# A change to a kernel

A Trainium2 kernel in Tile. Each change is traced through the code before it is run; then its result is given, and at the end why.

## The reference

~~~python
import math
import jax, jax.numpy as jnp
from jax import lax
import numpy as np
D_MODEL = 2048
BATCH = 1
SEQ = 512
DEPTH = 1
D_MIX = D_MODEL
D_A = D_MIX // 2
D_B = D_MIX - D_A
N_HEADS_A = 8
HD_A = D_A // N_HEADS_A
N_GROUPS_B = 8
CHUNK = 128
CONV_W = 3
EMB_DIM = 33
N_BANDS = (EMB_DIM - 1) // 2
FILTER_ORDER = 64
DECAY_TARGET = 1e-2
FAST_DECAY_PCT = 0.3
SLOW_DECAY_PCT = 1.5
D_FF = 5504
D_IN = 2 * D_A + 3 * D_B
EPS = 1e-6
kernel_name = "hybrid_sgu_hyena_convglu_encoder"
def rms_norm(x, g):
    xf = x.astype(jnp.float32)
    y = xf * lax.rsqrt(jnp.mean(xf * xf, axis=-1, keepdims=True) + EPS)
    return (y * g.astype(jnp.float32)).astype(x.dtype)
def dwconv3(x, w, b):
    xp = jnp.pad(x, ((0, 0), (1, 1), (0, 0)))
    return xp[:, :-2] * w[0] + xp[:, 1:-1] * w[1] + xp[:, 2:] * w[2] + b
def positional_features(L):
    t = jnp.linspace(0.0, 1.0, L, dtype=jnp.float32)[:, None]
    w = (2.0 * math.pi / L) * jnp.arange(L, dtype=jnp.float32)[:, None]
    f = jnp.linspace(1e-4, N_BANDS - 1, N_BANDS, dtype=jnp.float32)[None]
    z = jnp.concatenate([t, jnp.cos(f * w), -jnp.sin(f * w)], axis=-1)
    return z, t
def hyena_filter(L, w1, b1, w2, b2, w3, b3, freq, wout):
    f32 = jnp.float32
    z, t = positional_features(L)
    fr = freq.astype(f32)
    h = jnp.sin(fr * (z @ w1.astype(f32) + b1.astype(f32)))
    h = jnp.sin(fr * (h @ w2.astype(f32) + b2.astype(f32)))
    h = jnp.sin(fr * (h @ w3.astype(f32) + b3.astype(f32)))
    h = h @ wout.astype(f32)
    max_decay = math.log(DECAY_TARGET) / FAST_DECAY_PCT
    min_decay = math.log(DECAY_TARGET) / SLOW_DECAY_PCT
    deltas = jnp.abs(jnp.linspace(min_decay, max_decay, D_B, dtype=f32))
    window = jnp.exp(-t * jnp.concatenate([deltas, deltas])[None])
    h = h * window
    h_fwd, h_bwd = h[:, :D_B], h[:, D_B:]
    k = jnp.concatenate([h_fwd, jnp.zeros((1, D_B), f32), h_bwd[:0:-1]], axis=0)
    l1 = jnp.sum(jnp.abs(k), axis=0, keepdims=True)
    return k / (l1 + EPS)
def bidir_long_conv(v, k):
    L = v.shape[1]
    V = jnp.fft.rfft(v.astype(jnp.float32), n=2 * L, axis=1)
    K = jnp.fft.rfft(k, n=2 * L, axis=0)
    return jnp.fft.irfft(V * K[None], n=2 * L, axis=1)[:, :L]
def setup_inputs(seed: int = 0) -> dict:
    key = jax.random.key(seed)
    ks = jax.random.split(key, 32)
    def nrm(k, shape, scale):
        return jax.random.normal(k, shape, jnp.float32) * scale
    def gain(k, shape):
        return 1.0 + 0.02 * jax.random.normal(k, shape, jnp.float32)
    Dp = DEPTH
    return {
        "x": nrm(ks[0], (BATCH, SEQ, D_MODEL), 1.0),
        "norm1_g": gain(ks[1], (Dp, D_MODEL)),
        "w_in": nrm(ks[2], (Dp, D_MODEL, D_IN), D_MODEL ** -0.5),
        "sgu_norm_g": gain(ks[3], (Dp, D_A)),
        "sgu_w": nrm(ks[4], (Dp, N_HEADS_A, CHUNK, CHUNK), CHUNK ** -0.5),
        "sgu_b": gain(ks[5], (Dp, N_HEADS_A, CHUNK)),
        "hy_conv_w": nrm(ks[6], (Dp, CONV_W, 3 * D_B), CONV_W ** -0.5),
        "hy_conv_b": nrm(ks[7], (Dp, 3 * D_B), 0.02),
        "hy_f_w1": nrm(ks[8], (Dp, EMB_DIM, FILTER_ORDER), EMB_DIM ** -0.5),
        "hy_f_b1": nrm(ks[9], (Dp, FILTER_ORDER), 0.1),
        "hy_f_w2": nrm(ks[10], (Dp, FILTER_ORDER, FILTER_ORDER), FILTER_ORDER ** -0.5),
        "hy_f_b2": nrm(ks[11], (Dp, FILTER_ORDER), 0.1),
        "hy_f_w3": nrm(ks[12], (Dp, FILTER_ORDER, FILTER_ORDER), FILTER_ORDER ** -0.5),
        "hy_f_b3": nrm(ks[13], (Dp, FILTER_ORDER), 0.1),
        "hy_f_freq": gain(ks[14], (Dp, FILTER_ORDER)),
        "hy_f_wout": nrm(ks[15], (Dp, FILTER_ORDER, 2 * D_B), FILTER_ORDER ** -0.5),
        "hy_d_skip": nrm(ks[16], (Dp, D_B), 1.0),
        "outnorm_a_g": gain(ks[17], (Dp, D_A)),
        "outnorm_b_g": gain(ks[18], (Dp, D_B)),
        "w_out": nrm(ks[19], (Dp, D_MIX, D_MODEL), D_MIX ** -0.5),
        "norm2_g": gain(ks[20], (Dp, D_MODEL)),
        "ffn_w_up": nrm(ks[21], (Dp, D_MODEL, 2 * D_FF), D_MODEL ** -0.5),
        "ffn_dw_w": nrm(ks[22], (Dp, CONV_W, D_FF), CONV_W ** -0.5),
        "ffn_dw_b": nrm(ks[23], (Dp, D_FF), 0.02),
        "ffn_w_down": nrm(ks[24], (Dp, D_FF, D_MODEL), D_FF ** -0.5),
        "final_g": gain(ks[25], (D_MODEL,)),
    }
def reference(x, norm1_g, w_in, sgu_norm_g, sgu_w, sgu_b, hy_conv_w, hy_conv_b,
              hy_f_w1, hy_f_b1, hy_f_w2, hy_f_b2, hy_f_w3, hy_f_b3, hy_f_freq,
              hy_f_wout, hy_d_skip, outnorm_a_g, outnorm_b_g, w_out, norm2_g,
              ffn_w_up, ffn_dw_w, ffn_dw_b, ffn_w_down, final_g):
    B, L, _ = x.shape
    n_chunks = L // CHUNK
    for l in range(DEPTH):
        h = rms_norm(x, norm1_g[l])
        p = h @ w_in[l]
        a_u = p[..., :D_A]
        a_v = p[..., D_A:2 * D_A]
        b_in = p[..., 2 * D_A:]
        zu = jax.nn.gelu(a_u, approximate=False)
        zv = rms_norm(jax.nn.gelu(a_v, approximate=False), sgu_norm_g[l])
        zv = zv.reshape(B, n_chunks, CHUNK, N_HEADS_A, HD_A)
        s = jnp.einsum('hij,bcjhd->bcihd', sgu_w[l], zv)
        s = s + sgu_b[l].T[None, None, :, :, None]
        y_a = zu * s.reshape(B, L, D_A)
        b_c = dwconv3(b_in, hy_conv_w[l], hy_conv_b[l])
        bx0 = b_c[..., :D_B]
        bx1 = b_c[..., D_B:2 * D_B]
        bv = b_c[..., 2 * D_B:]
        k = hyena_filter(L, hy_f_w1[l], hy_f_b1[l], hy_f_w2[l], hy_f_b2[l],
                         hy_f_w3[l], hy_f_b3[l], hy_f_freq[l], hy_f_wout[l])
        u = bv * bx1
        yc = bidir_long_conv(u, k).astype(x.dtype) + u * hy_d_skip[l]
        y_b = bx0 * yc
        merged = jnp.concatenate([rms_norm(y_a, outnorm_a_g[l]),
                                  rms_norm(y_b, outnorm_b_g[l])], axis=-1)
        x = x + merged @ w_out[l]
        h = rms_norm(x, norm2_g[l])
        gv = h @ ffn_w_up[l]
        g = dwconv3(gv[..., :D_FF], ffn_dw_w[l], ffn_dw_b[l])
        val = gv[..., D_FF:]
        x = x + (jax.nn.gelu(g, approximate=False) * val) @ ffn_w_down[l]
    return rms_norm(x, final_g)
_first_inputs = setup_inputs
def setup_inputs(seed=0):
    import zlib
    import numpy as np
    out = dict(_first_inputs(seed))
    spreads = {}
    factors = {'sgu_norm_g': 7.714,
     'sgu_b': 7.231,
     'hy_conv_b': 2.989,
     'hy_f_b1': 7.845,
     'hy_f_b2': 7.543,
     'hy_f_b3': 5.288,
     'hy_f_freq': 8.0,
     'outnorm_a_g': 5.229,
     'outnorm_b_g': 5.114,
     'norm2_g': 4.725,
     'ffn_dw_b': 6.721,
     'final_g': 2.728}
    for name, (base, spread) in spreads.items():
        noise = np.random.default_rng([zlib.crc32(name.encode()), seed]).standard_normal(out[name].shape)
        drawn = base * np.exp(spread * noise) if base else spread * noise
        out[name] = __import__('jax').numpy.asarray(drawn.astype(out[name].dtype))
    for name, factor in factors.items():
        out[name] = (out[name] * factor).astype(out[name].dtype)
    return out
_narrow_inputs = setup_inputs
def setup_inputs(seed=0):
    out = dict(_narrow_inputs(seed))
    wider = {'sgu_norm_g': 4.72, 'sgu_b': 4.7, 'outnorm_a_g': 3.3, 'outnorm_b_g': 3.33, 'final_g': 3.07}
    for name, times in wider.items():
        mean = out[name].mean()
        out[name] = (mean + times * (out[name] - mean)).astype(out[name].dtype)
    return out
_drawn_inputs = setup_inputs
def setup_inputs(seed=0):
    import zlib
    import numpy as np
    out = dict(_drawn_inputs(seed))
    spreads = {}
    factors = {}
    for name, (base, spread) in spreads.items():
        noise = np.random.default_rng([zlib.crc32(name.encode()), seed]).standard_normal(out[name].shape)
        drawn = base * np.exp(spread * noise) if base else spread * noise
        out[name] = __import__('jax').numpy.asarray(drawn.astype(out[name].dtype))
    for name, factor in factors.items():
        out[name] = (out[name] * factor).astype(out[name].dtype)
    return out
~~~

## The kernel

This version passes the check below. Parts that the changes do not touch are left out, as marked.

~~~python
import math
from contextlib import ExitStack
from itertools import chain
import numpy as np
import concourse.bass as bass
import concourse.tile as tile
from concourse import mybir
from concourse.masks import make_identity
from concourse._compat import with_exitstack
F32 = mybir.dt.float32
F32R = mybir.dt.float32r
AF = mybir.ActivationFunctionType
ALU = mybir.AluOpType
P = 128
D = 2048
L = 512
NT = L // P
KD = D // P
DA = 1024
CB = 1024
DFF = 5504
# ... lines 22 to 26 left out
CC = 256
NCC = CB // CC
QUARTER = {0: ("11", 0, 0), 1: ("12", 0, 1), 2: ("22", 1, 1), 4: ("21", 1, 0)}
# ... lines 30 to 33 left out
KS = 8
# ... lines 35 to 41 left out
def encoder_kernel(ctx: ExitStack, tc: tile.TileContext, a: dict, out: bass.AP):
    nc = tc.nc
    ACT, DVE, POOL, PE, SP = nc.scalar, nc.vector, nc.gpsimd, nc.tensor, nc.sync
    def f32(ap):
        return ap.bitcast(F32)
    def pool(name, side=None, space=None, stack=None):
        kw = dict(name=name, bufs=1, reuse_waits="tile")
        if side:
            kw["side"] = side
        if space:
            kw["space"] = space
        return (stack or ctx).enter_context(tc.tile_pool(**kw))
    psum = pool("psum", space=bass.MemoryType.PSUM)
    def bank(name):
        return psum.tile([P, 512], F32, tag="mm", name=name, bufs=4)
    def sbank(name):
        return psum.tile([P, 512], F32, tag="sd", name=name, bufs=4)
    const = pool("const")
    wp = pool("wp")
    dram = pool("dram", space=bass.MemoryType.DRAM)
    w_in, w_out = a["w_in"][0], a["w_out"][0]
    w_up, w_dn = a["ffn_w_up"][0], a["ffn_w_down"][0]
    groups = [(j, min(4, NFF - j)) for j in range(0, NFF, 4)]
    last = len(groups) - 1
    plan = []
    def plan_proj(src, c0, nf):
        plan.extend((src, k0, 2, c0, nf * P) for k0 in range(0, KD, 2))
    ffn_order = []
    for gi in range(len(groups)):
# ... lines 71 to 77 stand in the diff
            ffn_order += U
            for n, r in zip(((0, 2, 3, 2), (2, 2, 1, 2), (1, 2, 1, 3))[2 if half and gi == last else half], R):
                ffn_order += [r] + S[:n]
                S = S[n:]
    ffn_order += [("L", k0, q) for q in range(4) for k0 in range(0, groups[last][1], 2)]
    for c0 in (0, 512, DA, DA + 512):
        plan_proj(w_in, c0, 4)
    for g in range(2):
        plan_proj(w_in, 3 * CB + g * 512, 4)
        plan_proj(w_in, 4 * CB + g * 512, 4)
    for g in range(2):
        plan_proj(w_in, 2 * CB + g * 512, 4)
    for half in range(2):
        for q in range(4):
            plan.extend((w_out, half * 8 + k0, 2, q * 512, 512) for k0 in range(0, 8, 2))
    for e in ffn_order:
        if e[0] == "R":
            _, kind, gi, k0 = e
            j0, nf = groups[gi]
            plan.append((w_up, k0, 2, (0 if kind == "gate" else DFF) + j0 * P, nf * P))
        else:
            plan.append(e)
    raws, split_units = {}, {}
    st_ = {"dma": 0, "pre": 0, "split": 0, "use": 0}
    def load_raw(key):
        src, k0, nk, c0, n = key
        raw = wp.tile([P, 2, 512], F32, tag="raw", name="raw", bufs=3)
        rows = src[k0 * P : (k0 + nk) * P, c0 : c0 + n].rearrange("(k p) c -> p k c", p=P)
        if st_["dma"] == 0:
            for k in range(nk):
                SP.dma_start(raw[:, k : k + 1, :n], rows[:, k : k + 1, :])
        else:
            SP.dma_start(raw[:, :nk, :n], rows)
        return raw
    def exact_pair(hi, lo, src, eng=DVE):
        ACT.copy(hi, src)
        eng.tensor_tensor(lo, src, f32(hi), ALU.subtract)
# ... lines 115 to 117 left out
    def load(i):
        e = plan[i]
        if e[0] in ("S", "U"):
            key, u = e[:3], e[3]
            if u in QUARTER:
                name, ks, dh = QUARTER[u]
                raw = special["raw"]()
                if e[0] == "S":
                    j0, q = groups[e[1]][0], e[2] + 2 * dh
                    rows = w_dn[j0 * P : (j0 + 4) * P, q * 512 : (q + 1) * 512]
                    SP.dma_start(raw, rows.rearrange("(k s p) c -> p s k c", s=2, p=P)[:, ks])
                else:
                    j0, nf = groups[e[2]]
                    c0 = (0 if e[1] == "gate" else DFF) + (j0 + 2 * dh) * P
                    n = min(2, nf - 2 * dh) * P
                    rows = w_up[: KS * P, c0 : c0 + n].rearrange("(j s p) c -> p s j c", s=2, p=P)[:, ks]
                    r4 = by_four(raw)
                    if n < 256:
                        POOL.memset(r4[:, :, n:], 0.0)
                    SP.dma_start(r4[:, :, :n], rows)
                sraws[key, name] = raw
        elif e[0] == "L":
            _, k0, q = e
            raws[i] = load_raw((w_dn, groups[last][0] + k0, min(2, groups[last][1] - k0), q * 512, 512))
# ... lines 142 to 147 left out
    def prepare_to(n):
        while st_["pre"] < min(n, len(plan)):
            i = st_["pre"]
            dma_to(i + 1)
            if plan[i][0] in ("S", "U"):
# ... lines 153 to 158 left out
    def split_to(n):
        while st_["split"] < min(n, len(plan)):
            i = st_["split"]
            prepare_to(i + 1)
            raw = raws.pop(i)
            if plan[i][0] == "L":
                hi, lo, nk = special["last"](*plan[i][1:])
                exact_pair(hi, lo, raw[:, :nk, :])
            else:
                nk, n_ = (2, 512) if plan[i][0] in ("S", "U") else (plan[i][2], plan[i][4])
                hi = wp.tile([P, 2, 512], F32R, tag="hi", name="hi", bufs=3)
                lo = wp.tile([P, 2, 512], F32R, tag="lo", name="lo", bufs=3)
                if i == 0:
                    for k in range(nk):
                        exact_pair(hi[:, k, :n_], lo[:, k, :n_], raw[:, k, :n_])
                else:
                    exact_pair(hi[:, :nk, :n_], lo[:, :nk, :n_], raw[:, :nk, :n_])
            split_units[i] = (hi, lo)
            st_["split"] += 1
    def next_unit(key, between=None):
        i = st_["use"]
        if isinstance(key[0], str):
            assert plan[i] == key, (i, key, plan[i])
        else:
            assert plan[i][1:] == key[1:] and plan[i][0] is key[0], (i, key)
        prepare_to(i + 3)
        if between:
            between()
        split_to(i + 3)
        dma_to(i + 4)
        st_["use"] += 1
        return split_units.pop(i)
    def drain(gen):
        for _ in gen:
# ... lines 193 to 202 left out
    hH = Apool.tile([P, KD, L], F32R, name="hH")
    hL = Apool.tile([P, KD, L], F32R, name="hL")
# ... lines 205 to 207 left out
    cols1 = const.tile([P, KD + 4], F32, name="cols1")
    ACT.dma_start(cols1, a["cols"][:, : KD + 4])
    fcol = cols1[:, KD:]
# ... lines 211 to 216 left out
    xq = [xpool.tile([P, 4, L], F32, tag="xq", name="xq", bufs=4) for _ in range(4)]
    def load_x(k, n):
        SP.dma_start(xq[k // 4][:, k % 4 : k % 4 + n, :], a["xT"][:, k : k + n, :])
# ... lines 220 to 242 left out
    def rsqrt(r, ss, n):
        DVE.tensor_scalar(r, ss, 1.0 / n, EPS, ALU.mult, ALU.add)
        POOL.tensor_tensor(r, r, nhalf.broadcast_to(list(r.shape)), ALU.pow)
    def rms_col(acc, n, name):
        nt = acc.shape[-1] // P
        o = sbank("mc")
# ... lines 249 to 253 left out
    def row_of(r, name, nt=NT):
        o = sbank("mr")
# ... lines 256 to 258 left out
        ACT.copy(row[:, : nt * P], o[:, : nt * P])
        return row
    def square_into(acc, src, tmp, first, eng=None):
        if first:
            ACT.activation(acc, src, AF.Square)
        else:
            ACT.activation(tmp, src, AF.Square)
            (eng or POOL).tensor_tensor(acc, acc, tmp, ALU.add)
    def split_scaled(h, l, src, g):
        ACT.activation(h, src, AF.Copy, scale=g)
        DVE.scalar_tensor_tensor(l, src, g, f32(h), ALU.mult, ALU.subtract)
# ... lines 270 to 274 left out
    def load_xn(n):
        for i in range(len(xn), n):
            xn.append(xpool.tile([P, D // 2], F32, tag="xn", name="xn", bufs=2))
# ... lines 278 to 283 left out
    khat_d = dram.tile([NCC, P, 4 * 2 * CC], F32, name="khat_d")
# ... lines 285 to 293 left out
    def mlp_mm(i):
        hp = sbank("hp")
# ... lines 296 to 299 left out
    def mlp_sin(hp, i):
        n_ = hp.shape[0]
        s = fm.tile([P, L], F32, tag="s", name="s", bufs=1)[:n_, :]
        DVE.tensor_scalar(s, hp, fcol[:n_, i : i + 1], fcol[:n_, 3:4], ALU.add, ALU.mult)
        n = fm.tile([P, L], F32, tag="n", name="n", bufs=1)[:n_, :]
        DVE.tensor_scalar(n, s, 1.0 / TWO_PI, MAGIC, ALU.mult, ALU.add)
        DVE.tensor_scalar(n, n, MAGIC, None, ALU.subtract)
        for c in (C1, C2, C3):
            DVE.scalar_tensor_tensor(s, n, -c, s, ALU.mult, ALU.add)
# ... lines 309 to 311 left out
        hcur.append(h)
    h3 = fm.tile([P, L], F32R, name="h3")
    h0 = fm.tile([P, P], F32R, name="h0")
    def mlp_out():
        h = hcur[-1]
        t = fm.tile([P, L], F32R, name="h3t")
        ACT.copy(t, h)
        ACT.copy(h3[:FO, :], h[:FO, :])
        DVE.tensor_tensor(h3[FO:, :], h[FO:, :], f32(t[FO:, :]), ALU.subtract)
        DVE.tensor_copy(h0, f32(h3[:, :P]))
        DVE.tensor_scalar(h0[:, 0:1], f32(h0[:, 0:1]), 0.0, None, ALU.mult)
    def load_pair(H, Lo, raw, src, eng=ACT):
        eng.dma_start(raw, src)
        return lambda: exact_pair(H, Lo, raw)
    def forward_mm(cs, tab, rH, rL):
        Hs, Ls = tab
        res = []
        for half in range(2):
            o = sbank("fw")
            ov = o.rearrange("p (m c) -> p m c", m=2)
            for m in range(2):
                r = 2 * half + m
                mm3(ov[:, m, :], Hs[:, r, cs, :], Ls[:, r, cs, :], rH[:, r, :], rL[:, r, :], True, True)
            res.append(o)
        return res
    def butterfly(G, U, T):
        DVE.tensor_tensor(G[:, 0, :, 0, :], U[:, :, 0, :], U[:, :, 1, :], ALU.add)
        DVE.tensor_tensor(G[:, 1, :, 0, :], U[:, :, 0, :], U[:, :, 1, :], ALU.subtract)
        DVE.tensor_tensor(G[:, 0, 0, 1, :], T[:, 0, 0, :], T[:, 1, 1, :], ALU.subtract)
        DVE.tensor_tensor(G[:, 0, 1, 1, :], T[:, 1, 0, :], T[:, 0, 1, :], ALU.add)
        DVE.tensor_tensor(G[:, 1, 0, 1, :], T[:, 0, 0, :], T[:, 1, 1, :], ALU.add)
# ... lines 343 to 345 left out
    tab_pair = load_pair(tabH, tabL, fm.tile([P, 4, 2, P], F32, name="traw"), a["fwd"], SP)
    SP.dma_start(cols, a["cols"])
    def filter_pieces(tab):
# ... lines 349 to 360 left out
        def norm(c, ab):
            lp = sbank("lp")
# ... lines 363 to 365 left out
            DVE.tensor_scalar(rr, lp[:, 0:2], EPS, None, ALU.add)
            DVE.reciprocal(rr, rr)
            DVE.tensor_scalar(rr, rr, 1.0 / 512.0, None, ALU.mult)
# ... lines 369 to 374 left out
        for c in range(NCC):
            hh = []
            for d in range(2):
                h = fp.tile([P, NT, CC], F32, tag=f"h{d}", name=f"h{d}", bufs=1)
                for half in range(2):
                    o = sbank("fh")
                    ov = o.rearrange("p (m c) -> p m c", m=2)
                    for m in range(2):
                        tt = half * 2 + m
# ... lines 384 to 386 left out
                    hs = slice(half * 2, half * 2 + 2)
                    DVE.tensor_tensor(h[:, hs, :], ov, win[:, hs, :], ALU.mult)
                hh.append(h)
# ... lines 390 to 394 left out
            U = fp.tile([P, 2, 2, CC], F32, tag="U", name="U", bufs=1)
            T = fp.tile([P, 2, 2, CC], F32, tag="T", name="T", bufs=1)
# ... lines 397 to 453 left out
    def projA(src, c0, nf, done, rhs=None):
        ps = four("pa", nf) if rhs else [bank("pa") for _ in range(nf)]
        for k0 in range(0, KD, 2):
            hi, lo = next_unit((src, k0, 2, c0, nf * P))
            for kk in range(2):
                k = k0 + kk
                bh, bl = rhs(k) if rhs else (hH[:, k, :], hL[:, k, :])
                for f in range(nf):
                    fs_ = slice(f * P, (f + 1) * P)
# ... lines 463 to 483 left out
    def projB(g):
        ps = [bank("pv") for _ in range(NT)]
        for k0 in range(0, KD, 2):
            hi, lo = next_unit((w_in, k0, 2, DA + g * 512, 512))
# ... lines 488 to 622 left out
    def sgu_pieces():
        rv = const.tile([P, NT], F32, name="rv")
        DVE.tensor_tensor(rv, ssv[:, :, 0], ssv[:, :, 1], ALU.add)
        rsqrt(rv, rv, DA)
        acc_a = const.tile([P, L], F32, tag="acc", name="acc_a", bufs=1)
        def zsplit(h):
# ... lines 629 to 633 left out
            for t in range(NT):
                DVE.scalar_tensor_tensor(
                    zL[:, t, :], zs[t], rv[:, t : t + 1], f32(zH[:, t, :]), ALU.mult, ALU.subtract
# ... lines 637 to 642 left out
        for h in range(NH):
            if h + 1 < NH:
                z.append(zsplit(h + 1))
            zH, zL = z[h]
            obs = []
            for half in range(2):
                o = sbank("sg")
                for j in range(2):
                    t = half * 2 + j
                    dst = o[:, j * 256 : (j + 1) * 256]
                    PE.matmul(dst, zH[:, t, :], w2[:, h, :, :], start=True, stop=False)
                    PE.matmul(dst, zL[:, t, :], w2[:, h, :, :], start=False, stop=True)
                obs.append(o.rearrange("p (t w i) -> p t w i", t=2, w=2))
            st = mp.tile([P, NT, P], F32, tag="t0", name="st", bufs=3)
            for half in range(2):
                tl = mp.tile([P, 2, P], F32, tag="tl", name="tl", bufs=2)
                ACT.copy(tl, obs[half][:, :, 1, :])
                DVE.tensor_tensor(st[:, half * 2 : half * 2 + 2, :], obs[half][:, :, 0, :], tl, ALU.add)
            sbb = sb[:, h, :].unsqueeze(1).broadcast_to([P, NT, P])
            DVE.scalar_tensor_tensor(st, st, col("sgu", h), sbb, ALU.mult, ALU.add)
            ya = au[h]
            POOL.tensor_tensor(ya, ya, st.rearrange("p t i -> p (t i)"), ALU.mult)
# ... lines 665 to 672 left out
        for h in range(NH):
            ya = mp.tile([P, L], F32, tag="t0", name="yan", bufs=3)
            DVE.tensor_tensor(ya, au[h], ra, ALU.mult)
            H = yp.tile([P, L], F32R, tag="yh", name="yh", bufs=8)
            Lo = yl("ylo", F32R)
            split_scaled(H, Lo, ya, col("oa", h))
            yh.append(H)
            ya_l.append(Lo)
# ... lines 681 to 700 left out
    for H, Lo, src in (
# ... lines 702 to 704 left out
    ):
        split = load_pair(H, Lo, wp.tile(list(H.shape), F32, tag="raw", name="raw", bufs=3), src)
# ... lines 707 to 714 left out
    kp = pool("keep", side="right", stack=keep)
    xas = [kp.tile([P, 4, L], F32, tag=f"xa{i}", name=f"xa{i}", bufs=1) for i in range(2)]
    xbs = [kp.tile([P, 2, L], F32, tag="xb", name="xb", bufs=4) for i in range(4)]
# ... lines 718 to 720 left out
    dp = pool("long", side="right", stack=ds_)
    tab = (tabH, tabL)
    def out_group(half, q, ys, done):
        ps = [(sbank if half and q % 2 else bank)("po") for _ in range(4)]
        for k0 in range(0, 8, 2):
            hi, lo = next_unit((w_out, half * 8 + k0, 2, q * 512, 512))
            for kk in range(2):
                k = k0 + kk
                for f in range(4):
                    fs_ = slice(f * P, (f + 1) * P)
                    mm3(ps[f], hi[:, kk, fs_], lo[:, kk, fs_], *ys(k), k == 0, k == 7)
# ... lines 732 to 734 left out
    def done_a(q, ps):
        for f, o in enumerate(ps):
            ACT.copy(xa(4 * q + f), o)
    def quad(tag):
        return dp.tile([P, 2, 2, CC], F32, tag=tag, name=tag, bufs=1)
    def flat(ap):
        return ap.rearrange("p m c -> p (m c)")
    def spl(name):
        return dp.tile([P, 4, CC], F32R, tag="spl", name=name, bufs=4)
# ... lines 744 to 746 left out
    def load_kh(c):
        kh = dp.tile([P, 2, 2, 2 * CC], F32, tag="kh", name="kh", bufs=1)
        SP.dma_start(kh.rearrange("p i s c -> p (i s c)"), khat_d[c])
        conv[c] = {"kh": kh}
    def turn(c):
        H, Lo = spl("uH"), spl("uL")
        for i in range(2):
            o = sbank("ut")
# ... lines 755 to 757 left out
            cs = slice(i * P, (i + 1) * P)
            exact_pair(H[:, :, cs], Lo[:, :, cs], ov)
        conv[c]["u"] = (H, Lo)
    def forward(c):
        conv[c]["b"] = [forward_mm(cs, tab, *conv[c]["u"]) for cs in range(2)]
    def products(c):
        bs = conv[c].pop("b")
        G = dp.tile([P, 2, 2, 2, CC], F32, tag="G", name="G", bufs=1)
        U, T = quad("U"), quad("T")
        for cs in range(2):
            ACT.copy(flat(G[:, 1, cs]), bs[cs][1])
        for cs in range(2):
            DVE.tensor_tensor(flat(U[:, cs]), bs[cs][0], flat(G[:, 1, cs]), ALU.add)
            DVE.tensor_tensor(flat(T[:, cs]), bs[cs][0], flat(G[:, 1, cs]), ALU.subtract)
        butterfly(G, U, T)
        conv[c]["G"] = (G, U, T)
    def products2(c):
        (G, U, T), kh = conv[c].pop("G"), conv[c]["kh"]
# ... lines 776 to 778 left out
        p1, p2 = (t.rearrange("p i m c -> p i (m c)") for t in (U, T))
        DVE.tensor_tensor(p1, vr, kr, ALU.mult)
        DVE.tensor_tensor(p2, vi, ki, ALU.mult)
        DVE.tensor_tensor(vr, vr, ki, ALU.mult)
        DVE.tensor_tensor(vi, vi, kr, ALU.mult)
        DVE.tensor_tensor(p1, p1, p2, ALU.subtract)
        DVE.tensor_tensor(vr, vr, vi, ALU.add)
        conv[c]["Y"] = (G, U, T)
    def spectra(c, par):
        G, U, T = conv[c]["Y"]
        r0, r1_, i0, i1 = flat(U[:, 0]), flat(U[:, 1]), flat(G[:, 0, 0]), flat(G[:, 1, 0])
        S, op = ((T, ALU.add), (U, ALU.subtract))[par]
        H, Lo = spl("sH"), spl("sL")
        DVE.tensor_tensor(flat(S[:, 0]), r0, r1_, op)
        DVE.tensor_tensor(flat(S[:, 1]), i0, i1, op)
        exact_pair(H, Lo, S.rearrange("p s m c -> p (s m) c"))
        conv[c].setdefault("inv", []).append((H, Lo))
    def inverse(c, par):
        if par == 0:
            conv[c]["o"] = [sbank("iv") for _ in range(2)]
        sH, sL = conv[c]["inv"][par]
        for i in range(2):
            cs = slice(i * P, (i + 1) * P)
            o = conv[c]["o"][i].rearrange("p (q e m) -> p e q m", q=2, e=2)
            for n in range(4):
                mm3(
                    o[:, par],
                    sH[:, n, cs], sL[:, n, cs], invH[:, par * 4 + n, :], invL[:, par * 4 + n, :],
                    n == 0, n == 3,
                )
    def finish(c):
        Dt, St = quad("T"), quad("U")
        for i in range(2):
# ... lines 812 to 814 left out
            DVE.scalar_tensor_tensor(du, conv[c]["o"][i], rl1[:, ct : ct + 1], du, ALU.mult, ALU.add)
            DVE.tensor_tensor(du, du, x0[ct], ALU.mult)
            H, Lo = ut("ybH", F32R), xt("ybL", F32R)
            g = col("ob", ct)
            ACT.activation(pairs(H), eo(du), AF.Copy, scale=g)
            DVE.scalar_tensor_tensor(pairs(Lo), eo(du), g, f32(pairs(H)), ALU.mult, ALU.subtract)
            yb[ct] = (H, Lo)
            if ct == 0:
                ACT.activation(pairs(acc_b), eo(du), AF.Square)
            else:
                sq = flat(St[:, i])
                ACT.activation(pairs(sq), eo(du), AF.Square)
                DVE.tensor_tensor(acc_b, acc_b, sq, ALU.add)
        conv.pop(c)
# ... lines 829 to 856 left out
    def h2_tiles(pl, q):
        return pl.tile([P, 4, L], F32R, name=f"h2H{q}"), pl.tile([P, 4, L], F32R, name=f"h2L{q}")
    h2 = []
    def done_b(q, ps):
        ts_ = []
        for f, o in enumerate(ps):
            t = bo.tile([P, L], F32, tag="ev", name="tb", bufs=4)
            DVE.tensor_tensor(t, o, rbs[0], ALU.mult)
            ts_.append(t)
        for f, t in enumerate(ts_):
            x_ = xa(4 * q + f)
            POOL.tensor_tensor(t, t, res[q][:, f, :], ALU.add)
            DVE.tensor_tensor(x_, x_, t, ALU.add)
    res = []
    def load_res():
        q = len(res)
        t = bo.tile([P, 4, L], F32, tag="res", name="res", bufs=1)
        SP.dma_start(t, a["xT"][:, 4 * q : 4 * q + 4, :])
        res.append(t)
    def seven(v, H, Lo, s1):
        v = v.rearrange("p (k s) l -> p s k l", s=2)
        a11, a12, a21, a22 = (v[:, s, :, h * 256 : (h + 1) * 256] for h in range(2) for s in range(2))
        def hi(u, src):
            ACT.copy(H[:, u], src)
        def lo(u, src):
            DVE.tensor_tensor(Lo[:, u], src, f32(H[:, u]), ALU.subtract)
        def first():
            for u, src in ((0, a11), (4, a12), (6, a22)):
                hi(u, src)
            DVE.tensor_tensor(s1, a21, a22, ALU.add)
            DVE.tensor_tensor(a21, a11, a21, ALU.subtract)
            lo(0, a11)
        def second():
            hi(1, s1)
            hi(5, a21)
            for u, src in ((4, a12), (6, a22), (1, s1), (5, a21)):
                lo(u, src)
        def third():
            DVE.tensor_tensor(s1, s1, a11, ALU.subtract)
            hi(3, s1)
            DVE.tensor_tensor(a12, a12, s1, ALU.subtract)
            hi(2, a12)
            lo(3, s1)
            lo(2, a12)
        return [first, second, third]
    def by_two(t):
        return t.rearrange("p (k l) -> p k l", k=2)
# ... lines 904 to 906 left out
    def squares(q, new):
        if not ss2s:
            ss2s.append(const.tile([P, L], F32, tag="acc", name="ss2", bufs=1))
        for k in range(4 * q, 4 * q + 4):
            square_into(ss2s[0], xa(k), new(), k == 0)
    def norm2(q, hq, s1, new):
        if q < 2:
            for f in range(4):
                ACT.activation(hq[:, f, :], xa(4 * q + f), AF.Copy, scale=col("norm2", 4 * q + f))
            steps = seven(hq, *hc[q], s1)
        else:
            H, Lo = h2[q]
            steps = [
                lambda k=k: split_scaled(H[:, k % 4, :], Lo[:, k % 4, :], xa(k), col("norm2", k))
                for k in range(4 * q, 4 * q + 4)
            ]
        return steps + [lambda: squares(q, new)]
    ybk = lambda k: yb[k]
    main = chain(*[out_group(1, q, ybk, done_b) for q in range(4)])
    pos = [0]
    go_to(1)
    spectra(NCC - 1, 1)
    go_to(2)
    inverse(NCC - 1, 0)
    go_to(3)
    inverse(NCC - 1, 1)
    finish(NCC - 1)
    ds_.close()
    ts_k.close()
    bo = pool("bo", stack=left)
# ... lines 937 to 943 stand in the diff
    go_to(7)
    rbs.append(row_of(rbc[0], "rbb"))
# ... lines 946 to 960 stand in the diff
        step()
    go_to(32)
    left.close()
    A3 = pool("A3", side="right", stack=a2s)
    h2.append(h2_tiles(A3, 3))
    hc.append(hc_tiles(A3, 1))
    fst = ExitStack()
    ff = pool("ffn", stack=fst)
# ... lines 969 to 979 stand in the diff
    def hk(k):
        H, Lo = h2[k // 4]
        return H[:, k % 4, :], Lo[:, k % 4, :]
    def turn_x(k):
        o = sbank("xt")
# ... lines 985 to 991 stand in the diff
            k0 = k % 4 - (n - 1)
            for t in range(NT):
                SP.dma_start(
                    xd[q, t].rearrange("p (k c) -> p k c", k=4)[:, k0 : k0 + n], w[:, :, t * P : (t + 1) * P]
                )
    ps_of, begun = {}, set()
    gg, sums = {}, {}
    tmp = []
    def conv_pieces(gi):
        j0, nf = groups[gi]
        g = gg[gi]
        def times(f):
            DVE.tensor_tensor(g[:, f, :], g[:, f, :], r2[0], ALU.mult)
        def conv(f):
            w0, w1, w2_, b = (col(*n(j0 + f)) for n in fw)
            e, d = g[:, f, :], tmp[f % 2]
            ACT.activation(d, e, AF.Identity, bias=b, scale=w1)
            if f + 1 < nf:
                times(f + 1)
            DVE.scalar_tensor_tensor(d[:, 1:L], e[:, : L - 1], w0, d[:, 1:L], ALU.mult, ALU.add)
            DVE.scalar_tensor_tensor(d[:, : L - 1], e[:, 1:L], w2_, d[:, : L - 1], ALU.mult, ALU.add)
            ACT.activation(e, d, AF.Gelu)
            POOL.tensor_tensor(e, e, r2[0], ALU.mult)
        def start():
            times(0)
            conv(0)
        return [start] + [lambda f=f: conv(f) for f in range(1, nf)]
    def gate_out(gi):
        gg[gi] = kp.tile([P, 4, L], F32, tag="xa0", name="gg", bufs=1)
        sm = sums.pop(("gate", gi))
        for f, o in enumerate(ps_of.pop(("gate", gi))):
            DVE.tensor_tensor(gg[gi][:, f, :], sm[:, f, :], o, ALU.add)
        pieces.extend(conv_pieces(gi))
    def value_out(gi):
        while pieces:
            piece()
        g, sm = gg[gi], sums.pop(("value", gi))
        for f, o in enumerate(ps_of.pop(("value", gi))):
            DVE.tensor_tensor(sm[:, f, :], sm[:, f, :], o, ALU.add)
# ... lines 1031 to 1037 stand in the diff
            sets[gi] = (H, Lo)
            pieces.extend(seven(gg.pop(gi), H, Lo, by_two(tmp[0])))
    def banks_of(kind, gi):
        if (kind, gi) not in ps_of:
            ps_of[kind, gi] = [bank("pa") for _ in range(groups[gi][1])]
        return ps_of[kind, gi]
    def fresh(*bank_):
        new = bank_ not in begun
        begun.add(bank_)
        return new
    def outlet(kind, gi, done):
        if done:
            posts.append(lambda: (gate_out if kind == "gate" else value_out)(gi))
    def regular(e, hook=None):
        _, kind, gi, k0 = e
        j0, nf = groups[gi]
        hi, lo = next_unit((w_up, k0, 2, (0 if kind == "gate" else DFF) + j0 * P, nf * P), flush)
        ps = banks_of(kind, gi)
        end = gi > 0 or kind == "value"
        for kk in range(2):
            k = k0 + kk
            for f in range(nf):
                fs_ = slice(f * P, (f + 1) * P)
                bh, bl = hk(k)
                mm3(ps[f], hi[:, kk, fs_], lo[:, kk, fs_], bh, bl, fresh(kind, gi, f), end and k == KD - 1, True)
            if hook:
                hook(k)
        outlet(kind, gi, end and k0 == KD - 2)
    def upper(e):
        _, kind, gi, u = e
        nf = groups[gi][1]
        hi, lo = (by_four(w) for w in next_unit(e, flush))
        ps = banks_of(kind, gi)
        if u == 0:
            sums[kind, gi] = kp.tile([P, 4, L], F32, tag="xa1", name="sums", bufs=1)
        sm = sums[kind, gi]
        n2 = nf - 2
        first, second = slice(0, 256), slice(256, 512)
        if u in (0, 1):
            chains[kind, "ab"[u]] = by_two(sbank("u" + "ab"[u]))
        for f in range(2):
            if f >= n2 and u in (1, 2, 5):
                continue
            if u in (0, 3, 5, 1):
                o, new = chains[kind, "b" if u == 1 else "a"][:, f, :], u < 2 and f == 0
            else:
                f_ = f + 2 * (u == 2)
                o, new = ps[f_][:, (first, second)[u == 6]], fresh(kind, gi, f_)
            for j in range(4):
                cs = slice(f * P, (f + 1) * P)
                H, Lo = hc[j // 2]
                end = j == 3
                mm3(o, hi[:, j, cs], lo[:, j, cs], H[:, u, j % 2, :], Lo[:, u, j % 2, :], new and j == 0, end, True)
        def out_0():
            ACT.copy(sm[:, :2, first], chains[kind, "a"])
        def out_3():
            x_ = sm[:, 2:nf, first]
            ACT.copy(x_, chains[kind, "a"][:, :n2])
            DVE.tensor_tensor(x_, x_, chains[kind, "b"][:, :n2], ALU.add)
        def out_5():
            ACT.copy(sm[:, :2, second], chains[kind, "a"])
            DVE.tensor_tensor(sm[:, 2:nf, second], sm[:, :n2, second], chains[kind, "b"][:, :n2], ALU.add)
        if u in (0, 3, 5):
            posts.append((out_0, out_3, out_5)[(0, 3, 5).index(u)])
# ... lines 1102 to 1123 stand in the diff
            for k in range(2):
                mm3(
# ... lines 1126 to 1132 stand in the diff
        n = k - KS
        if n == 0:
# ... lines 1135 to 1141 stand in the diff
            rows.append(rms_col(ss2s[0], D, "r2c"))
        elif n == 6:
# ... lines 1144 to 1151 stand in the diff
        if e[0] == "S":
# ... lines 1153 to 1161 stand in the diff
    tail = ExitStack()
    lp_ = pool("last", side="right", stack=tail)
    j0, nf = groups[last]
    lH = lp_.tile([P, nf, D], F32R, name="lH")
    lL = lp_.tile([P, nf, D], F32R, name="lL")
    aH = lp_.tile([P, nf, L], F32R, name="laH")
    aL = lp_.tile([P, nf, L], F32R, name="laL")
    ssf = const.tile([P, NT, 4], F32, name="ssf")
    grow = lp_.tile([P, D], F32, name="grow")
    SP.dma_start(grow, a["final_g"].partition_broadcast(P))
    def last_pair(k0, q):
        nk = min(2, nf - k0)
        cs = slice(q * 512, (q + 1) * 512)
        return lH[:, k0 : k0 + nk, cs], lL[:, k0 : k0 + nk, cs], nk
    special["last"] = last_pair
    def last_operands():
        while pieces:
            piece()
        g = gg.pop(last)
        for f in range(nf):
            exact_pair(aH[:, f, :], aL[:, f, :], g[:, f, :])
    fin = {}
    def load_fin(t, q):
        if t not in fin:
            pl, tag = ((lp_, "fin0"), (lp_, "fin1"), (kp, "xa1"), (kp, "xa0"))[t]
            w = pl.tile([P, 4, L], F32, tag=tag, name="fin", bufs=1)
            fin[t] = [w[:, i, :] for i in range(4)]
        SP.dma_start(fin[t][q], xd[q, t])
    for e in units:
# ... lines 1191 to 1193 left out
        if e == ("S", last - 1, 1, 4):
            last_operands()
    def last_out(t, q):
        o = ps_of.pop(("last", t, q))
        x_ = fin[t][q]
        DVE.tensor_tensor(x_, x_, o, ALU.add)
        ACT.activation(tmp[q % 2], x_, AF.Square, accum_out=ssf[:, t, q : q + 1])
        if (t, q) != (NT - 1, 3):
            DVE.tensor_tensor(x_, x_, grow[:, q * 512 : (q + 1) * 512], ALU.mult)
    def last_mm(t, q, k):
        if k == 0:
            ps_of["last", t, q] = (sbank if (q + t) % 2 else bank)("pl")
        cs = slice(q * 512, (q + 1) * 512)
        ts_ = slice(t * P, (t + 1) * P)
        mm3(ps_of["last", t, q], aH[:, k, ts_], aL[:, k, ts_], lH[:, k, cs], lL[:, k, cs], k == 0, k == nf - 1)
    def leave(t):
        r = const.tile([P, NT], F32, tag="rc", name="r3", bufs=3)
        DVE.tensor_reduce(r[:, 1:2], ssf[:, t, :], mybir.AxisListType.X, ALU.add)
        rsqrt(r[:, 0:1], r[:, 1:2], D)
        for q in range(4):
            x_ = fin[t][q]
            if q == 3 and t == NT - 1:
                DVE.scalar_tensor_tensor(x_, x_, r[:, 0:1], grow[:, 3 * 512 :], ALU.mult, ALU.mult)
            elif q == 1 or q == 2:
                ACT.activation(x_, x_, AF.Copy, scale=r[:, 0:1])
            else:
                DVE.tensor_scalar(x_, x_, r[:, 0:1], None, ALU.mult)
        for q in (0, 1, 3, 2):
            SP.dma_start(out[t * P : (t + 1) * P, q * 512 : (q + 1) * 512], fin[t][q])
# ... lines 1223 to 1225 left out
    for q in range(4):
        for k0 in range(0, nf, 2):
            next_unit(("L", k0, q), flush)
# ... lines 1229 to 1233 left out
        posts.extend(lambda t=t, q=q: last_out(t, q) for t in range(2))
    for t in range(2, NT):
        for q in range(4):
            for k in range(nf):
                last_mm(t, q, k)
            flush()
            if q < 2 and t == 2:
                leave(q)
            elif t == 3 and q == 1:
# ... lines 1243 to 1248 left out
def shape_constants():
# ... lines 1250 to 1257 left out
    lo, hi = math.log(1e-2) / 1.5, math.log(1e-2) / 0.3
    deltas = np.abs(np.linspace(lo, hi, CB, dtype=np.float32))
# ... lines 1260 to 1270 left out
_VECS = [
    ("norm1", "norm1_g"), ("norm2", "norm2_g"), ("sgu", "sgu_norm_g"), ("oa", "outnorm_a_g"),
# ... lines 1273 to 1275 left out
_SIZES = {
    "norm1": D, "norm2": D, "sgu": DA, "oa": DA, "ob": CB, "dskip": CB, "cb": 3 * CB, "cw": 9 * CB,
# ... lines 1278 to 1281 left out
for _n, _ in _VECS:
# ... lines 1283 to 1287 left out
def laid_out(inputs, zT):
# ... lines 1289 to 1291 left out
    g["xT"] = np.ascontiguousarray(x.T.reshape(KD, P, L).transpose(1, 0, 2))
    cols = [np.asarray(inputs[n]).reshape(-1, P).T for _, n in _VECS]
# ... lines 1294 to 1301 left out
def kernel(**inputs):
# ... lines 1303 to 1307 left out
    given = laid_out(inputs, tables.pop("zT"))
    given.update(tables)
    for name, v in given.items():
        arrays[f"in_{name}"] = v
        aps[name] = nc.dram_tensor(f"in_{name}", v.shape, mybir.dt.from_np(v.dtype), kind="ExternalInput").ap()
    out = nc.dram_tensor("out_0", (L, D), F32, kind="ExternalOutput").ap()
# ... lines 1314 to 1317 left out
~~~

## The check

Each version is built for the chip and then run in the instruction-level simulator with its race detector on. The run must end, and the outputs must be finite and agree with the reference within bounds. A version can fail by a data race, a semaphore race, a deadlock, NaN or inf, wrong values, a read of memory that it has not written, or a refusal by the build. The simulator fills memory that was never written with NaN and refuses most reads of bytes that still belong to an earlier tile. Tile gives a tile its slot at its first write; tiles of one tag take their slots in the order in which the code first writes them, while other ready work may be reordered; a deadlock over slots is found when the kernel is built. The race detector takes semaphore waits and drains, with what follows from them, as order. Queue order serves between TensorE's matmuls and transposes, except in the row-tile case below; on another engine it does not order a compute instruction's write after an earlier compute instruction's read, whatever the distance. It also counts as data races, when nothing orders them, two engines on one PSUM bank and 32-partition quadrant, reads included; two matmuls from different row tiles of one tiling mode into one bank and quadrant; and two Pool instructions in which different Q7 cores both read or both write the same 16 partitions, the cores being counted from each operand's start partition. A wait on an engine's compute instruction covers its earlier compute instructions. Most reads of SBUF or PSUM bytes last written under another tensor's name are refused, padding included.

## Change 1, to the kernel above

~~~diff
--- before.py
+++ after.py
@@ -71,7 +71,7 @@
         for half, kind in enumerate(("gate", "value")):
             R = [("R", kind, gi, k0) for k0 in range(KS, KD, 2)]
             U = [("U", kind, gi, u) for u in range(7)]
-            S = [("S", gi - 1, half, u) for u in range(7)] if gi else []
+            S = [("S", gi - 1, half, u) for u in (0, 1, 2, 3, 5, 4, 6)] if gi else []
             if gi == 0:
                 ffn_order += U + R if half else R + U
                 continue
@@ -937,7 +937,7 @@
     a2s = ExitStack()
     A2 = pool("A2", side="right", stack=a2s)
     hc.append(hc_tiles(A2, 0))
-    h2.extend((None, None))
+    hq0 = A2.tile([P, 4, L], F32, tag="q2", name="hq0", bufs=1)
     load_res()
     go_to(5)
     rbc.append(rms_col(acc_b, 1024, "rbc"))
@@ -946,15 +946,14 @@
     def new_ev():
         return bo.tile([P, L], F32, tag="ev", name="sq2", bufs=4)
     go_to(10)
-    hq0 = bo.tile([P, 4, L], F32, tag="res", name="hq0", bufs=1)
+    load_res()
     for n, step in enumerate(norm2(0, hq0, by_two(new_ev()), new_ev)):
         step()
         go_to(11 + n)
-    load_res()
+    h2.extend((None, None, (A2.tile([P, 4, L], F32R, tag="q2", name="h2H2", bufs=1), A2.tile([P, 4, L], F32R, name="h2L2"))))
     go_to(18)
     load_res()
     squares(1, new_ev)
-    h2.append(h2_tiles(A2, 2))
     go_to(26)
     load_res()
     for step in norm2(2, None, None, new_ev):
@@ -969,11 +968,14 @@
     fw = (lambda i: ("fw", i), lambda i: ("fw", NFF + i), lambda i: ("fw", 2 * NFF + i), lambda i: ("fb", i))
     r2, sets = [], {}
     xd = dram.tile([4, NT, P, 512], F32, name="xd")
+    shared = dram.tile([2, 2, P, 512], F32, name="shared")
     special["raw"] = lambda: kp.tile([P, 2, 512], F32, tag="xb", name="sraw", bufs=4)
-    posts, pieces = [], []
+    posts, later, pieces = [], [], []
     def flush():
         while posts:
             posts.pop(0)()
+        posts.extend(later)
+        later.clear()
     def piece():
         if pieces:
             pieces.pop(0)()
@@ -985,7 +987,10 @@
         q, x_ = k // 4, xa(k)
         for t in range(NT):
             PE.transpose(o[:, t * P : (t + 1) * P], x_[:, t * P : (t + 1) * P], ident)
-        ACT.copy(x_, o)
+        if k % 3:
+            ACT.copy(x_, o)
+        else:
+            DVE.tensor_copy(x_, o)
         w = xas[q] if k < 8 else xbs[k // 2 - 4]
         n = w.shape[1]
         if k % n == n - 1:
@@ -1031,7 +1036,7 @@
         nf = groups[gi][1]
         for f in range(0, nf, 2):
             fs_ = slice(f, min(f + 2, nf))
-            DVE.tensor_tensor(g[:, fs_, :], g[:, fs_, :], sm[:, fs_, :], ALU.mult)
+            later.append(lambda fs_=fs_: DVE.tensor_tensor(g[:, fs_, :], g[:, fs_, :], sm[:, fs_, :], ALU.mult))
         if gi < last:
             H = ff.tile([P, 7, 2, 256], F32R, tag="aH", name="aH", bufs=1)
             Lo = ff.tile([P, 7, 2, 256], F32R, tag="aL", name="aL", bufs=1)
@@ -1102,22 +1107,36 @@
         outlet(kind, gi, gi == 0 and kind == "gate" and u == 6)
     chains = {}
     CHAIN = "aeeagcc"
-    OUTS = ([(0, 0)], [(1, 1)], [(0, 1)], [(0, 1), (1, 0), (1, 1)], [(0, 0)], [(1, 1)], [(1, 0)])
-    def down_out(dp, u):
-        st = ff.tile([P, 2, 512], F32, tag="cs", name="cs", bufs=2)
+    OUTS = ((0, 0), (1, 1), (0, 1), None, (0, 0), (1, 1), (1, 0))
+    def down_out(gi, dp, u):
+        st = ff.tile([P, 2, 512], F32, tag="cs", name="cs", bufs=3)
         for tp in range(2):
             ACT.copy(st[:, tp, :], chains[dp, CHAIN[u]][tp])
-        for th, dh in OUTS[u]:
-            dst = xd[dp + 2 * dh, 2 * th : 2 * th + 2].rearrange("t p c -> p t c")
-            POOL.dma_start(dst, st, accum_op=ALU.add)
+        def quarter(th, dh):
+            return xd[dp + 2 * dh, 2 * th : 2 * th + 2]
+        if u != 3:
+            POOL.dma_start(quarter(*OUTS[u]).rearrange("t p c -> p t c"), st, accum_op=ALU.add)
+            return
+        sh = shared[dp].rearrange("t p c -> p t c")
+        if gi == 0:
+            SP.dma_start(sh, st)
+        else:
+            POOL.dma_start(sh, st, accum_op=ALU.add)
+        if gi == last - 1:
+            for th, dh in ((0, 1), (1, 0), (1, 1)):
+                POOL.dma_start(
+                    quarter(th, dh).rearrange("t p c -> (t p) c"), shared[dp].rearrange("t p c -> (t p) c"),
+                    accum_op=ALU.add,
+                )
     def strassen(e):
         _, gi, dp, u = e
         H, Lo = sets[gi]
         if u == 0:
             for c in "ea":
                 chains[dp, c] = [sbank("s" + c) for _ in range(2)]
-        elif u in (4, 5):
-            chains[dp, CHAIN[u]] = [sbank("s" + CHAIN[u]) for _ in range(2)]
+        elif u == 5:
+            for c in "gc":
+                chains[dp, c] = [sbank("s" + c) for _ in range(2)]
         hi, lo = next_unit(e, flush)
         for tp in range(2):
             ts_ = slice(tp * P, (tp + 1) * P)
@@ -1126,7 +1145,7 @@
                     chains[dp, CHAIN[u]][tp], H[:, u, k, ts_], Lo[:, u, k, ts_], hi[:, k, :], lo[:, k, :],
                     k == 0 and u not in (2, 3, 6), k == 1, True,
                 )
-        posts.append(lambda: down_out(dp, u))
+        posts.append(lambda: down_out(gi, dp, u))
     def new_sq():
         return ff.tile([P, L], F32, tag="aL", name="sq2", bufs=1)
     def first_hook(k):
@@ -1135,7 +1154,7 @@
             for step in norm2(3, None, None, new_sq):
                 step()
             hq1 = ff.tile([P, 4, L], F32, tag="aH", name="hq1", bufs=1)
-            rows.extend(norm2(1, hq1, by_two(A3.tile([P, L], F32, name="s1")), new_sq)[:3])
+            rows.extend(norm2(1, hq1, ff.tile([P, 2, 256], F32, tag="cs", name="s1", bufs=3), new_sq)[:3])
         elif n < 4:
             rows.pop(0)()
         elif n == 4:
@@ -1144,8 +1163,8 @@
             r2.append(row_of(rows[0], "r2"))
             tmp.append(const.tile([P, L], F32, tag="acc", name="tmp0", bufs=1))
             tmp.append(const.tile([P, L], F32, tag="rb", name="tmp1", bufs=2))
-        for j in (2 * n, 2 * n + 1):
-            turn_x((j + 8) % KD)
+        for j in (3 * n // 2, 3 * n // 2 + 1)[: 2 - n % 2]:
+            turn_x(j + 8 if j < 8 else j - 4)
     rows = []
     units = iter(ffn_order)
     for e in units:
@@ -1153,9 +1172,14 @@
             strassen(e)
         elif e[0] == "U":
             upper(e)
+            if e[1:3] == ("gate", 0) and e[3] < 4:
+                turn_x(e[3])
         else:
             regular(e, first_hook if e[1:3] == ("gate", 0) else None)
-        piece()
+            if e[1] == "gate" and e[3] == KS:
+                piece()
+        if e[0] != "U":
+            piece()
         if e == ("R", "value", last, KD - 2):
             break
     a2s.close()
~~~

### Trace

1. Hunks in order.
 - S order becomes 0,1,2,3,5,4,6.
 - `hq0` moves from pool `bo` tag "res" to A2 tag "q2", which it then shares with `h2H2`. One `load_res` moves earlier.
 - DRAM tile `shared` and list `later` appear, and `flush` moves `later` into `posts` after its loop.
 - `turn_x` evacuates on DVE when k % 3 is 0.
 - The gate-value multiply in `value_out` goes to `later`.
 - `down_out` sends product 3 to `shared`; "cs" gets 3 slots; g and c banks are made at u == 5.
 - The scratch `s1` moves to "cs".
 - The hook's `turn_x` index list changes, and U units of gate 0 call `turn_x(0..3)`.
 - `piece()` is skipped after U, with an extra one after the gate's R at KS.

2. S order and banks. With `CHAIN = "aeeagcc"`, c starts at u=5 (`u not in (2, 3, 6)` makes start true) and u=6 adds to it; u=4 starts g. The order 5,4,6 keeps c's start before its addition. Tag "sd" has 4 banks: e and a hold 4. c takes its slots at u=5 after the copies of u=2 and u=3, which are flushed by then. No cycle appears.

3. `hq0` and `h2H2`. Both are 4*512*4 = 8192 bytes per partition under "q2", bufs=1. `hq0` is last read by the steps of `norm2(0, ...)`, all traced before `norm2(2, ...)` first writes h2[2]. The `go_to` calls between them do not touch it. "res" then carries only res tiles, in order. This closes.

4. `shared`. At gi == 0 `SP.dma_start(sh, st)` writes all of shared[dp] before later accumulates. At gi == last - 1 it is added to the same three quarters that the old `OUTS` entry for u=3 named. The sum over gi is the same and Tile orders the DRAM accesses. The accumulating DMAs are issued from POOL, as the Trainium skill requires in "DMA: Bandwidth & Descriptors".

5. `turn_x` evacuation. `DVE.tensor_copy(x_, o)` reads PSUM and writes SBUF in fp32, which is legal for that engine.

6. Hook indices: does `(3 * n // 2, 3 * n // 2 + 1)[: 2 - n % 2]` cover j = 0..11 once each? `regular` calls `hook(k)` for k = 8..15, so n = 0..7.
 - n=0: (0,1), both kept: 0, 1.
 - n=1: 3//2 = 1, tuple (1,2), one kept: 1.
 - n=2: 3, 4. n=3: 9//2 = 4, one kept: 4.
 - n=4: 6, 7. n=5: 15//2 = 7: 7.
 - n=6: 9, 10. n=7: 21//2 = 10: 10.
 The set is {0,1,3,4,6,7,9,10}; 1, 4, 7 and 10 occur twice, and 2, 5, 8 and 11 never occur. Through `turn_x(j + 8 if j < 8 else j - 4)`, the tiles 10, 13, 4 and 7 are never turned, and 9, 12, 15 and 6 are turned twice. The U calls add only 0..3.

7. What follows in `xd`? The store sits under `if k % n == n - 1`, where n is 4 for k < 8 and 2 above.
 - q=0: k=3 is called from U u=3, so xd[0] is written.
 - q=1: the only trigger is k=7, which is never called. No store to xd[1] is issued anywhere in the printed code.
 - q=2: k=9 and k=11 trigger, but tile 10 goes out unturned and 9 is stored a second time after a second transpose.
 - q=3: the trigger k=13 is missing, so columns 0..255 of xd[3] are not written; k=15 writes the other half.
 The previous list, 2n and 2n+1 with `(j + 8) % KD`, reached all 16 tiles, so this is new.

8. Who reads those bytes first? For gi = 0 products, dp = 1, u = 0, `quarter(0, 0)` is xd[1, 0:2], and `POOL.dma_start(..., st, accum_op=ALU.add)` reads its destination before it writes. The skill's "DMA: Bandwidth & Descriptors" says that an accumulate reads the destination and writes it later. No earlier write reached xd[1], so this is a read of DRAM never written, which the simulator holds as NaN. u = 1 with dp = 1 then meets the hole in xd[3]. Later `SP.dma_start(fin[t][q], xd[q, t])` would read the NaN.

9. Deferred multiply: can `seven` read g too early? For value gi in 1..last-1, the counts (2,2,1,2) place S0 S1, S2 S3, S5, then S4 S6 after the last R. The flush in S4 runs `value_out`, which puts the multiplies in `later` and extends `pieces` with `seven`; the flush then only moves them to `posts`. After S4, `if e[0] != "U": piece()` runs `first()`, which copies and splits g, and overwrites a21, before the multiply is traced at S6's flush. So products 0 and 1 of those groups use wrong operands: a second fault, of finite wrong values.
 For gi = 0 the next units are U, which run no piece, so the multiply lands at U1. For the last group, S5 runs `value_out`, S4's flush runs the multiply, and `last_operands` follows S4, in order.

10. Remaining places. `s1` in "cs" holds 2*256*4 = 2048 bytes in slots of 4096, and its three steps end before any `down_out`. The third "cs" slot adds 4096 bytes against the removed A3 `s1` of 2048; the total cannot be formed from printed lines. `turn_x(0..3)` come after `norm2(0, ...)` has read those tiles.

11. Ranking. Step 6 holds on every schedule, and its missing store is met at the first dp = 1 accumulate of group 0, as soon as the DMA reads xd[1]. The fault of step 9 would show only in the final comparison. The expected failure is a read of never-written DRAM; it could also be reported as the NaN that this read brings in.

Verdict before the run: it reads memory that it has not written, or goes out of bounds (chance of passing: 2 in 100).

### Result

The version produced NaN or inf.

~~~text
NonfiniteError: xd_5607 has 32768 nan elements, 50%
~~~

## Trying a fix

Steps 6 and 7 found it. The message's 32768 elements at 50% imply a 65536-element block; columns 0..255 of one `xd[3, t]` fit, so likely a `load_fin` read rather than step 8's accumulate. Round the index up; step 9's early `seven` is mended too.

~~~diff
--- before.py
+++ after.py
@@ -1042,5 +1042,5 @@
             Lo = ff.tile([P, 7, 2, 256], F32R, tag="aL", name="aL", bufs=1)
             sets[gi] = (H, Lo)
-            pieces.extend(seven(gg.pop(gi), H, Lo, by_two(tmp[0])))
+            later.append(lambda: pieces.extend(seven(gg.pop(gi), H, Lo, by_two(tmp[0]))))
     def banks_of(kind, gi):
         if (kind, gi) not in ps_of:
@@ -1164,5 +1164,5 @@
             tmp.append(const.tile([P, L], F32, tag="acc", name="tmp0", bufs=1))
             tmp.append(const.tile([P, L], F32, tag="rb", name="tmp1", bufs=2))
-        for j in (3 * n // 2, 3 * n // 2 + 1)[: 2 - n % 2]:
+        for j in ((3 * n + 1) // 2, (3 * n + 1) // 2 + 1)[: 2 - n % 2]:
             turn_x(j + 8 if j < 8 else j - 4)
     rows = []
~~~

The hook now takes 0,1 | 2 | 3,4 | 5 | 6,7 | 8 | 9,10 | 11, so tiles 8..15 and 4..7 are turned once and every `xd` store is issued. `seven` enters `pieces` behind its multiplies; its steps then follow S6 and the next gate's first R, before any product needs them. No tile or byte is added. Remaining risk: left-out lines, and a fault in `shared` hidden by the NaN. Chance of passing: 80 in 100.

The patched version passed the check.

The patched version passed; it was not run on a chip. The patch cures the fault: all twelve hook tiles are turned once. It gives up only the earlier tracing of `seven`. The second edit was not tested alone. "its steps then follow S6 and the next gate's first R" fails for group 0: two steps follow that R, and the third follows the R after it, still before S0.

## Why change 1 failed

The rule is the check's: memory never written holds NaN, and a store that hangs on one index is issued only if that index occurs. The earlier `2 * n, 2 * n + 1` with `% KD` covered all 16 tiles. A chip would be harmed (not run): it would add products to whatever DRAM held, and the residual tiles 4 to 7, 12 and 13 would be missing.

The trace in hindsight. Steps 6 and 7 decided it; their lists recount correctly. Step 11's "as soon as the DMA reads xd[1]" does not fit the message, since an xd[1] block would be wholly NaN. Why xd[1] was not reported is not shown. Step 9's "products 0 and 1 of those groups use wrong operands" falls short: a11 is split, and `s1` and a21 are formed, before the multiply, so products 0, 1, 2, 3 and 5 are wrong (not run). The result settles that the unwritten DRAM is reported as NaN elements. The `load_fin` calls are on left-out lines, so which access was checked stays open.

To carry over. When a change redistributes per-tile work over loop trips with integer division and slicing, list the indices for every trip and confirm each occurs exactly once. Then check every store that is triggered only by particular indices.
